# Expert phase: order of the second-half activation split and transposes in groups of one full tile plus a half tile

A Trainium2 kernel in raw Bass, reviewed for correctness before it was run.

## The reference

~~~python
import jax, jax.numpy as jnp
from jax import lax
import numpy as np
D_MODEL = 1024
BATCH = 1
SEQ = 2048
DEPTH = 1
MIX_WIDTH = D_MODEL
GLA_HEADS = 4
GLA_DV = (MIX_WIDTH // 2) // GLA_HEADS
GLA_DK = GLA_DV // 2
GLA_GATE_RANK = 16
GLA_GATE_NORM = 16.0
GLA_CHUNK = 16
RET_HEADS = 4
RET_DK = (MIX_WIDTH // 2) // RET_HEADS
RET_DV = RET_DK
RET_CHUNK = 128
ROPE_BASE = 10000.0
N_EXPERTS = 32
TOP_K = 4
D_EXPERT = D_MODEL
SWIGLU_LIMIT = 7.0
SWIGLU_ALPHA = 1.702
EPS = 1e-6
GLA_QK = GLA_HEADS * GLA_DK
GLA_VW = GLA_HEADS * GLA_DV
RET_QK = RET_HEADS * RET_DK
RET_VW = RET_HEADS * RET_DV
MIX_IN = 2 * GLA_QK + 2 * GLA_VW + GLA_GATE_RANK + 2 * RET_QK + 2 * RET_VW
kernel_name = 'hymba_gla_retnet_moe_adaln'
def rmsnorm(x, w):
    xf = x.astype(jnp.float32)
    y = xf * lax.rsqrt(jnp.mean(xf * xf, axis=-1, keepdims=True) + EPS)
    return (y * w.astype(jnp.float32)).astype(x.dtype)
def layernorm_nobias(x, w):
    xf = x.astype(jnp.float32)
    mu = jnp.mean(xf, axis=-1, keepdims=True)
    var = jnp.mean(jnp.square(xf - mu), axis=-1, keepdims=True)
    return ((xf - mu) * lax.rsqrt(var + EPS) * w.astype(jnp.float32))
def rotary(x, positions):
    half = x.shape[-1] // 2
    inv = ROPE_BASE ** (-jnp.arange(half, dtype=jnp.float32) / half)
    ang = positions.astype(jnp.float32)[..., None] * inv
    cos = jnp.cos(ang)[:, :, None, :]
    sin = jnp.sin(ang)[:, :, None, :]
    x1, x2 = x[..., :half].astype(jnp.float32), x[..., half:].astype(jnp.float32)
    return jnp.concatenate([x1 * cos - x2 * sin, x1 * sin + x2 * cos], axis=-1).astype(x.dtype)
def chunk_state_scan(decay, U):
    def step(S, inp):
        d, u = inp
        return d * S + u, S
    _, prev = lax.scan(step, jnp.zeros_like(U[0]), (decay, U))
    return prev
def gla_chunked(q, k, v, log_a):
    B, S, H, dk = q.shape
    dv = v.shape[-1]
    C = GLA_CHUNK
    N = S // C
    q = q.reshape(B, N, C, H, dk)
    k = k.reshape(B, N, C, H, dk)
    v = v.reshape(B, N, C, H, dv)
    b = jnp.cumsum(log_a.astype(jnp.float32).reshape(B, N, C, H, dk), axis=2)
    causal = jnp.tril(jnp.ones((C, C), dtype=bool))[:, :, None, None]
    diff = b[:, :, :, None] - b[:, :, None, :]
    decay = jnp.exp(jnp.where(causal, diff, -jnp.inf))
    A = jnp.einsum('bntshd,bnshd->bnhts', decay * q[:, :, :, None], k)
    o_intra = jnp.einsum('bnhts,bnshv->bnthv', A, v)
    b_last = b[:, :, -1]
    k_up = k * jnp.exp(b_last[:, :, None] - b)
    U = jnp.einsum('bnshd,bnshv->nbhdv', k_up, v).astype(jnp.float32)
    chunk_decay = jnp.exp(b_last).transpose(1, 0, 2, 3)[..., None]
    S_prev = chunk_state_scan(chunk_decay, U)
    o_inter = jnp.einsum('bnthd,nbhdv->bnthv', q * jnp.exp(b), S_prev)
    return (o_intra + o_inter).reshape(B, S, H, dv)
def retention_chunked(q, k, v, log_gamma):
    B, S, H, dk = q.shape
    dv = v.shape[-1]
    C = RET_CHUNK
    N = S // C
    q = q.reshape(B, N, C, H, dk)
    k = k.reshape(B, N, C, H, dk)
    v = v.reshape(B, N, C, H, dv)
    idx = jnp.arange(C, dtype=jnp.float32)
    rel = idx[:, None] - idx[None, :]
    Dmask = jnp.where((rel >= 0)[None], jnp.exp(rel[None] * log_gamma[:, None, None]), 0.0)
    scores = jnp.einsum('bnthd,bnshd->bnhts', q, k) * Dmask
    o_intra = jnp.einsum('bnhts,bnshv->bnthv', scores, v)
    xi = jnp.exp((idx + 1.0)[:, None] * log_gamma[None, :])
    zeta = jnp.exp((C - 1.0 - idx)[:, None] * log_gamma[None, :])
    U = jnp.einsum('bnshd,bnshv->nbhdv', k * zeta[None, None, :, :, None], v).astype(jnp.float32)
    chunk_decay = jnp.broadcast_to(jnp.exp(C * log_gamma)[None, None, :, None, None], (N, 1, H, 1, 1))
    R_prev = chunk_state_scan(chunk_decay, U)
    o_inter = jnp.einsum('bnthd,nbhdv->bnthv', q * xi[None, None, :, :, None], R_prev)
    return (o_intra + o_inter).reshape(B, S, H, dv)
def hybrid_mixer(h, positions, w_in, w_gk2, b_gk, gla_onorm, ret_onorm, w_out):
    B, S, _ = h.shape
    sizes = [GLA_QK, GLA_QK, GLA_VW, GLA_VW, GLA_GATE_RANK, RET_QK, RET_QK, RET_VW, RET_VW]
    cuts = np.cumsum(sizes)[:-1].tolist()
    proj = h @ w_in
    gq, gk, gv, gg, glr, rq, rk, rv, rg = jnp.split(proj, cuts, axis=-1)
    gq = gq.reshape(B, S, GLA_HEADS, GLA_DK) * (GLA_DK ** -0.5)
    gk = gk.reshape(B, S, GLA_HEADS, GLA_DK)
    gv = gv.reshape(B, S, GLA_HEADS, GLA_DV)
    log_a = jax.nn.log_sigmoid((glr @ w_gk2 + b_gk).astype(jnp.float32)) / GLA_GATE_NORM
    log_a = log_a.reshape(B, S, GLA_HEADS, GLA_DK)
    o_gla = gla_chunked(gq, gk, gv, log_a)
    o_gla = rmsnorm(o_gla.astype(jnp.float32), gla_onorm) * jax.nn.silu(gg.reshape(B, S, GLA_HEADS, GLA_DV).astype(jnp.float32))
    log_gamma = jnp.log(1.0 - jnp.exp2(-5.0 - jnp.arange(RET_HEADS, dtype=jnp.float32)))
    rq = rotary(rq.reshape(B, S, RET_HEADS, RET_DK), positions)
    rk = rotary(rk.reshape(B, S, RET_HEADS, RET_DK), positions) * (RET_DK ** -0.5)
    rv = rv.reshape(B, S, RET_HEADS, RET_DV)
    o_ret = retention_chunked(rq, rk, rv, log_gamma)
    o_ret = layernorm_nobias(o_ret, ret_onorm) * jax.nn.silu(rg.reshape(B, S, RET_HEADS, RET_DV).astype(jnp.float32))
    o = jnp.concatenate([o_gla.reshape(B, S, GLA_VW), o_ret.reshape(B, S, RET_VW)], axis=-1).astype(h.dtype)
    return o @ w_out
def moe_ffn(h, w_router, b_router, w_gu, b_gu, w_down, b_down):
    B, S, D = h.shape
    T = B * S
    hf = h.reshape(T, D)
    logits = (hf @ w_router + b_router).astype(jnp.float32)
    top_val, top_idx = lax.top_k(logits, TOP_K)
    weights = jax.nn.softmax(top_val, axis=-1).astype(h.dtype)
    flat_e = top_idx.reshape(-1)
    order = jnp.argsort(flat_e)
    sorted_e = flat_e[order]
    tok = order // TOP_K
    group_sizes = jnp.bincount(flat_e, length=N_EXPERTS).astype(jnp.int32)
    xs = hf[tok]
    gu = lax.ragged_dot(xs, w_gu, group_sizes) + b_gu[sorted_e]
    gate, up = jnp.split(gu, 2, axis=-1)
    gate = jnp.minimum(gate, SWIGLU_LIMIT)
    up = jnp.clip(up, -SWIGLU_LIMIT, SWIGLU_LIMIT)
    act = (up + 1.0) * (gate * jax.nn.sigmoid(SWIGLU_ALPHA * gate))
    out = lax.ragged_dot(act.astype(h.dtype), w_down, group_sizes) + b_down[sorted_e]
    out = out * weights.reshape(-1)[order][:, None]
    y = jnp.zeros((T, D), dtype=out.dtype).at[tok].add(out)
    return y.reshape(B, S, D).astype(h.dtype)
def setup_inputs(seed: int = 0) -> dict:
    key = jax.random.key(seed)
    ks = jax.random.split(key, 24)
    f32 = jnp.float32
    L, D, E, F = DEPTH, D_MODEL, N_EXPERTS, D_EXPERT
    nrm = lambda k, shape, fan: jax.random.normal(k, shape, f32) * (fan ** -0.5)
    x = jax.random.normal(ks[0], (BATCH, SEQ, D), f32)
    c = jax.random.normal(ks[1], (BATCH, D), f32)
    positions = (jnp.arange(SEQ, dtype=jnp.int32)[None, :]
                 + jax.random.randint(ks[2], (BATCH, 1), 0, 1024, dtype=jnp.int32))
    return {
        'x': x,
        'c': c,
        'positions': positions,
        'w_ada': nrm(ks[3], (L, D, 6 * D), D),
        'b_ada': 0.02 * jax.random.normal(ks[4], (L, 6 * D), f32),
        'norm1': 1.0 + 0.05 * jax.random.normal(ks[5], (L, D), f32),
        'w_in': nrm(ks[6], (L, D, MIX_IN), D),
        'w_gk2': nrm(ks[7], (L, GLA_GATE_RANK, GLA_QK), GLA_GATE_RANK),
        'b_gk': 0.1 * jax.random.normal(ks[8], (L, GLA_QK), f32),
        'gla_onorm': 1.0 + 0.05 * jax.random.normal(ks[9], (L, GLA_DV), f32),
        'ret_onorm': 1.0 + 0.05 * jax.random.normal(ks[10], (L, RET_DV), f32),
        'w_out': nrm(ks[11], (L, MIX_WIDTH, D), MIX_WIDTH),
        'norm2': 1.0 + 0.05 * jax.random.normal(ks[12], (L, D), f32),
        'w_router': nrm(ks[13], (L, D, E), D),
        'b_router': 0.01 * jax.random.normal(ks[14], (L, E), f32),
        'w_gu': nrm(ks[15], (L, E, D, 2 * F), D),
        'b_gu': 0.02 * jax.random.normal(ks[16], (L, E, 2 * F), f32),
        'w_down': nrm(ks[17], (L, E, F, D), F),
        'b_down': 0.02 * jax.random.normal(ks[18], (L, E, D), f32),
        'norm_f': 1.0 + 0.05 * jax.random.normal(ks[19], (D,), f32),
    }
def reference(x, c, positions, w_ada, b_ada, norm1, w_in, w_gk2, b_gk, gla_onorm, ret_onorm,
              w_out, norm2, w_router, b_router, w_gu, b_gu, w_down, b_down, norm_f):
    for l in range(DEPTH):
        mod = jax.nn.silu(c) @ w_ada[l] + b_ada[l]
        sh1, sc1, g1, sh2, sc2, g2 = jnp.split(mod[:, None, :], 6, axis=-1)
        h = rmsnorm(x, norm1[l]) * (1.0 + sc1) + sh1
        x = x + g1 * hybrid_mixer(h, positions, w_in[l], w_gk2[l], b_gk[l],
                                  gla_onorm[l], ret_onorm[l], w_out[l])
        h = rmsnorm(x, norm2[l]) * (1.0 + sc2) + sh2
        x = x + g2 * moe_ffn(h, w_router[l], b_router[l], w_gu[l], b_gu[l], w_down[l], b_down[l])
    return rmsnorm(x, norm_f)
_drawn_inputs = setup_inputs
def setup_inputs(seed=0):
    import zlib
    import numpy as np
    out = dict(_drawn_inputs(seed))
    spreads = {}
    factors = {'b_router': 2.673, 'b_gu': 6.905, 'b_down': 8.0}
    for name, (base, spread) in spreads.items():
        noise = np.random.default_rng([zlib.crc32(name.encode()), seed]).standard_normal(out[name].shape)
        drawn = base * np.exp(spread * noise) if base else spread * noise
        out[name] = __import__('jax').numpy.asarray(drawn.astype(out[name].dtype))
    for name, factor in factors.items():
        out[name] = (out[name] * factor).astype(out[name].dtype)
    return out
~~~

## The kernel before

This version passed the check below.

Parts that the change does not touch are left out, as marked.

~~~python
from contextlib import ExitStack
import numpy as np
import concourse.bass as bass
from concourse import mybir
P = 128
F32 = mybir.dt.float32
F32R = mybir.dt.float32r
I32 = mybir.dt.int32
ALU = mybir.AluOpType
ACT = mybir.ActivationFunctionType
AX_X = mybir.AxisListType.X
D = 1024
S = 2048
NT = S // P
KD = D // P
N = 512
EPS = 1e-6
GH, GDK, GDV, RANK = 4, 64, 128, 16
RH, RDK = 4, 128
GATE_NORM = 16.0
SUB = 32
ROPE_BASE = 10000.0
PROJ = 3584
NC_IN = PROJ // N
GLR = 1536
C_GQ, C_GK, C_GV, C_GG = 0, 256, 512, 1024
C_RQ, C_RK, C_RV, C_RG = 1536, 2048, 2560, 3072
E = 32
TOPK = 4
GT = 3
HALF, HR = GT, P // 2
SLOTS = GT + 1
HALF_BIT = 4
ROWS = S + P
PLACES = E * NT
NG = (S * TOPK - E) // (GT * P) + E
PIECES = 4
SK = KD // PIECES
RAW = 2 * PIECES
FIELDS = 7
LIMIT = 7.0
SIG = 1.702
def w_in_column(chunk):
    return chunk * N + (RANK if chunk * N >= GLR else 0)
class Kit:
    def __init__(self, nc, ctx, phase):
        self.nc, self.ctx, self.phase, self.signals = nc, ctx, phase, []
    def sb(self, name, shape, dt=F32):
        return self.ctx.enter_context(self.nc.sbuf_tensor(f"{self.phase}_{name}", shape, dt))
    def ps(self, name, shape):
        return self.ctx.enter_context(self.nc.psum_tensor(f"{self.phase}_bank_{name}", shape, F32))
    def sem(self, name):
        self.signals.append(self.nc.alloc_semaphore(f"{self.phase}_{name}"))
# ... lines 54 to 128 left out
CONST_AT = constants()[1]
CONST_SHARED = CONST_AT["inv_freq"][0]
GAMMA_TILE = [float(np.exp(P * np.log(1.0 - 2.0 ** (-5.0 - h)))) for h in range(RH)]
def modulation_programs(nc, k, A, keep):
    FIRST, ORDER = 4, (0, 2, 1, 3)
    HK = KD // 2
# ... lines 135 to 262 left out
def projection_programs(nc, k, A, keep):
    HT = NT // 2
    CHUNKS, QUARTERS = 2 * NC_IN, 4
    QROWS = KD // QUARTERS
    raw = keep["w_raw"]
    hhi, hlo = (k.sb(n, [P, KD, HT, P], F32R) for n in ("h_hi", "h_lo"))
    MODS, PIECES = 4, 2
# ... lines 270 to 289 left out
    HALF = RDK // 2
# ... lines 291 to 296 left out
    TWO_PI = 2 * np.pi
# ... lines 298 to 300 left out
    MAGIC = 12582912.0
# ... lines 302 to 305 left out
    C_SILU, C_Q, C_K, C_V = (C_GG // N, C_RG // N), C_RQ // N, C_RK // N, C_RV // N
    C_POST = (C_Q, C_K, C_V)
# ... lines 308 to 708 left out
def phase_mixer(nc, k, A, keep):
    FROM = CONST_AT["sum_to"][0]
    own_const = k.sb("const", [P, sum(w for _, w in CONST_AT.values()) - FROM])
    PAIR = GH // 2
    NSUB = P // SUB
    kcols = [SUB * (i + 1) for i in range(NSUB)]
    kfrom = [sum(kcols[:i]) for i in range(NSUB)]
    KW = sum(kcols)
    MOST_EXP = float(np.exp(80.0))
    GV, GG, RK, RV, RG = (n * N for n in range(5))
# ... lines 719 to 736 left out
    R = k.sb("ret_state", [P, RH, RDK])
# ... lines 738 to 1122 left out
def routing_programs(nc, k, A, keep):
# ... lines 1124 to 1174 left out
    NOWHERE = 3.0e38
# ... lines 1176 to 1284 left out
    def vector(dve):
# ... lines 1286 to 1289 left out
        SETUP, BEFORE, PER = own.n + 1, 15, 25
# ... lines 1291 to 1415 left out
        fin(nc.vector.tensor_tensor(col[:, 5:6], number, of_cumg, ALU.subtract))
        fin(nc.vector.tensor_scalar(col[:, 5:6], col[:, 5:6], float(GT), None, ALU.mult))
        fin(nc.vector.tensor_tensor(col[:, 6:7], of_full, col[:, 5:6], ALU.subtract))
        fin(nc.vector.tensor_scalar(table[:, 1:2], col[:, 6:7], float(GT), 0.0, ALU.min, ALU.max))
        one = sel[:, 0:1]
        fin(nc.vector.tensor_scalar(one, col[:, 6:7], 1.0, None, ALU.is_equal))
        fin(nc.vector.scalar_tensor_tensor(out=one, in0=col[:, 5:6], scalar=0.0, in1=one, op0=ALU.is_gt, op1=ALU.mult))
        fin(nc.vector.scalar_tensor_tensor(out=table[:, 1:2], in0=col[:, 6:7], scalar=GT + 1.0, in1=table[:, 1:2],
                                           op0=ALU.is_equal, op1=ALU.subtract))
        fin(nc.vector.tensor_tensor(table[:, 1:2], one, table[:, 1:2], ALU.subtract))
# ... lines 1426 to 1523 left out
def expert_programs(nc, k, A, keep):
    const = keep["const"]
    NCH, NGU = 6, 4
    raw = pieces_of(keep["raw"])
    whi, wlo = ([keep["first"][:, part], keep["split"][:, part]] for part in range(2))
    ahi, alo = k.sb("a_hi", [P, SLOTS, KD, P], F32R), k.sb("a_lo", [P, GT, KD, P], F32R)
    bias = k.sb("bias", [P, 2 * D])
    g2 = k.sb("g2", [P, D])
# ... lines 1532 to 1536 left out
    half_lo, half_gu = k.sb("half_lo", [HR, N]), k.sb("half_gate_up", [HR, N])
    rec = k.sb("rec", [P, PLACES + GT, 2], I32)
    next_token, token, share = k.sb("next_token", [P, SLOTS], I32), k.sb("token", [P, SLOTS], I32), k.sb("share", [P, SLOTS + 1])
    table = k.sb("table", [1, FIELDS * (NG + 2)], I32)
# ... lines 1541 to 1556 left out
    MOST_GATE = SIG * LIMIT / (1.0 + np.exp(-SIG * LIMIT))
    def weighted_at(c, t):
        if t == HALF:
            return half_gu[:] if c == NGU + 1 else act_row[0:HR, HALF]
        return gu[:, 1] if c == NGU + 1 and t == 0 else act_row[:, t]
    def bank(c, t):
        return c % 2 if t == 0 else t + 1
    def column(c):
        return (c % 2) * D + (c // 2) * N
    EXPERT, TILES, BEFORE, PLACE, COUNT, TOTAL, HALVES = range(FIELDS)
    WORD = 1 << 23
# ... lines 1568 to 1577 left out
    class Group:
        def __init__(self, eng, g):
# ... lines 1580 to 1582 left out
            self.U = self.T + self.H
            self.half_at = self.T * self.H
            self.before = (self.word >> 6) & 255
            self.g = g
# ... lines 1587 to 1604 left out
    def sync(sp):
# ... lines 1606 to 1620 left out
        with sp.Fori(0, NG) as g:
            with sp.If(count > g):
                G = Group(sp, g)
# ... lines 1624 to 1637 left out
    def gpsimd(pool):
# ... lines 1639 to 1645 left out
        pool.wait_ge(rec_in, 16)
        nc.gpsimd.tensor_copy(next_token[:, 0:GT], rec[:, 0:GT, 0]).then_inc(next_set, 1)
        pool.wait_ge(next_set, 1)
        pool.sem_inc(wait_carrier, 1)
# ... lines 1650 to 1656 left out
        first = full_tiles(load_word(pool, 0))
        for t in range(1, GT):
            with pool.If(first > t):
                fetch_tile(t)
# ... lines 1661 to 1674 left out
        with pool.Fori(0, NG) as g:
            with pool.If(count > g):
                G = Group(pool, g)
                next_word = load_word(pool, g + 1)
                with pool.If(G.nT > 0):
                    pool.wait_ge(tx_done, G.before + G.U + 1)
                    pool.sem_inc(wait_carrier, 1)
                    place = place_in(next_word)
                    nc.gpsimd.tensor_copy(next_token[:, 0:GT], rec[:, bass.ds(place, GT), 0]).then_inc(next_set, 1)
                    place = place_in(next_word, G.nT)
                    nc.gpsimd.tensor_copy(next_token[:, HALF:SLOTS], rec[:, bass.ds(place, 1), 0]).then_inc(next_set, 1)
                    pool.wait_ge(next_set, g * 2 + 4)
                    pool.sem_inc(wait_carrier, 1)
                    for t in range(GT):
                        with pool.If(G.nT > t):
                            fetch_tile(t)
# ... lines 1691 to 1697 left out
                place = place_in(G.word)
                nc.gpsimd.tensor_copy(token[:, 0:GT], rec[:, bass.ds(place, GT), 0]).then_inc(token_set, 1)
                nc.gpsimd.tensor_copy(share[:, 0:GT], rec[:].bitcast(F32)[:, bass.ds(place, GT), 1]).then_inc(share_set, 1)
                place = place_in(G.word, G.T)
                nc.gpsimd.tensor_copy(token[:, HALF:SLOTS], rec[:, bass.ds(place, 1), 0]).then_inc(token_set, 1)
                nc.gpsimd.tensor_copy(share[:, HALF:SLOTS], rec[:].bitcast(F32)[:, bass.ds(place, 1), 1]).then_inc(share_set, 1)
                pool.wait_ge(token_set, g * 2 + 2)
                pool.sem_inc(wait_carrier, 1)
                for c in (NGU, NGU + 1):
                    for t in range(SLOTS):
                        with pool.If(G.has(t)):
# ... lines 1709 to 1711 left out
                            pool.indirect_dma_start(
                                out=keep["y"][c - NGU],
                                out_offset=bass.IndirectOffsetOnAxis(ap=token[0:rows, t:t + 1], axis=0),
                                in_=weighted_at(c, t), in_offset=None, compute_op=ALU.add).then_inc(y_out[c - NGU], 16)
    def scalar(act):
        act.wait_ge(rows_left, LEFT)
        listed = keep["places"].rearrange("(p q) c -> p q c", p=P)
        act.dma_start(rec[:, 0:GT], listed[:, 0:GT]).then_inc(rec_in, 16)
        for s in raw_in:
            act.sem_inc(s, 16)
# ... lines 1722 to 1735 left out
        act.wait_ge(rows_in, 16)
        act.dma_start(rec[:, GT:PLACES], listed[:, GT:PLACES]).then_inc(rest_in, 16)
        rows_hi(0, 0)
        act.wait_ge(word_set, 1)
        count = field(act, 0, COUNT, NG)
        with act.Fori(0, NG) as g:
            with act.If(count > g):
                G = Group(act, g)
# ... lines 1744 to 1755 left out
                def own_half_hi(after):
                    with act.If(G.half_at == after):
                        rows_hi(G.turn(HALF), HALF)
                for n in range(PIECES, 2 * PIECES + PIECES // 2):
                    if n % 2 == 0 and n // 2 - 1 <= GT:
                        t = n // 2 - 1
                        if t < GT:
                            own_rows_hi(t)
                        own_half_hi(t)
# ... lines 1765 to 1785 left out
                for n in range(5 * PIECES + PIECES // 2, 6 * PIECES):
                    weights_hi(g, n, G.chunks_before(NGU))
                for t in range(1, SLOTS):
                    with act.If(G.has(t)):
                        activations_hi(1, t)
                for half in range(2):
                    with act.If(nT > 0):
                        for n in range(half * PIECES // 2, (half + 1) * PIECES // 2):
                            weights_hi(g + 1, n, G.chunks_before(NGU + 1))
                act.nop()
    def vector(dve):
        dve.wait_ge(rows_left, LEFT)
        dve.wait_ge(keep["table_t"], 3)
        own = Steps(dve, word_step)
        own(nc.vector.tensor_copy(table[:].rearrange("o (g f) -> o f g", f=FIELDS),
                                  keep["fields"].rearrange("o (f g) -> o f g", f=FIELDS)))
        fields = table[:].rearrange("o (g f) -> o g f", f=FIELDS)
        one, made = fields[:, 0:NG + 1], word[:].unsqueeze(2)
        own(nc.vector.scalar_tensor_tensor(out=made, in0=fields[:, 1:NG + 2, TILES:TILES + 1], scalar=8.0,
                                           in1=one[:, :, TILES:TILES + 1], op0=ALU.mult, op1=ALU.add))
        own(nc.vector.scalar_tensor_tensor(out=made, in0=one[:, :, BEFORE:BEFORE + 1], scalar=64.0, in1=made,
                                           op0=ALU.mult, op1=ALU.add))
        nc.vector.scalar_tensor_tensor(out=made, in0=one[:, :, PLACE:PLACE + 1], scalar=16384.0, in1=made,
                                       op0=ALU.mult, op1=ALU.add).then_inc(word_set, 1)
        dve.wait_ge(word_set, 1)
        def weights_lo(g, n):
            dve.wait_ge(hi_done, g * (PIECES * NCH) + n + 1)
            c, j = n // PIECES, n % PIECES
            rows = slice(j * SK, (j + 1) * SK)
            nc.vector.tensor_tensor(wlo[c % 2][:, rows], raw[:, n % RAW], whi[c % 2][:, rows],
                                    ALU.subtract).then_inc(lo_done, 1)
        def rows_lo(turn, t):
            n = HR if t == HALF else P
            for b in range(2):
                dve.wait_ge(xhi_done, turn * 2 + (b + 1))
                at = slice(4 * b, 4 * b + 4)
                out = xhi[:, t, at, HR:P] if t == HALF else xlo[:, t, at]
                nc.vector.tensor_tensor(out, tx[:, b, :, 0:n], xhi[:, t, at, 0:n], ALU.subtract).then_inc(xlo_done, 1)
        def join(G, c):
            dve.wait_ge(mm_done, G.chunk_tile(c, HALF))
            lo = acc[HR:P, bank(c, HALF)]
            if c < NGU:
                ins = nc.vector.tensor_tensor(half_lo[:], lo, bias[HR:P, column(c):column(c) + N], ALU.add)
            else:
                ins = nc.vector.tensor_copy(half_lo[:], lo)
            ins.then_inc(half_step, 1)
            dve.wait_ge(half_step, G.halves * 8 + (c + 1 if c < NGU else 2 * c - 3))
        def gate_bias(G, g, q, t):
            c = 2 * q
            if t == HALF:
                if q == 0:
                    dve.wait_ge(y_out[1], G.landed(0))
                    dve.wait_ge(act_done, G.before * 2 + 1)
                else:
                    dve.wait_ge(act_done, G.pair_tile(0, HALF))
                join(G, c)
                nc.vector.tensor_tensor(half_gu[:], acc[0:HR, bank(c, t)], half_lo[:], ALU.add).then_inc(read_done, 1)
                return
            if q == 0 and t == 0:
                dve.wait_ge(bias_in, (g + 1) * 16)
            if q == 0 and t == 1:
                dve.wait_ge(y_out[1], G.landed(0))
            if q == 0 and t < 2:
                dve.wait_ge(act_done, G.before * 2 + 1)
            elif t < 2:
                dve.wait_ge(act_done, G.before * 2 + G.U + 1)
            else:
                dve.wait_ge(sg_done, G.pair_tile(q, t - 2) - 1)
            dve.wait_ge(mm_done, G.chunk_tile(c, t))
            nc.vector.tensor_tensor(gu[:, t % 2], acc[:, bank(c, t)], bias[:, column(c):column(c) + N],
                                    ALU.add).then_inc(read_done, 1)
        def up_times_gate(G, q, t):
            c, u = 2 * q + 1, t % 2
            if t == HALF:
                dve.wait_ge(sg_done, G.pair_tile(q, t) - 1)
                join(G, c)
                nc.vector.scalar_tensor_tensor(out=half_gu[:], in0=acc[0:HR, bank(c, t)], scalar=1.0, in1=half_lo[:],
                                               op0=ALU.add, op1=ALU.add).then_inc(read_done, 1)
                dve.wait_ge(read_done, G.chunk_tile(c, t))
                nc.vector.tensor_scalar(half_gu[:], half_gu[:], LIMIT + 1.0, 1.0 - LIMIT, ALU.min, ALU.max
                                        ).then_inc(clip_step, 1)
                dve.wait_ge(clip_step, G.pair_tile(q, t) - 1)
                nc.vector.scalar_tensor_tensor(out=act_row[0:HR, t], in0=act_row[0:HR, t], scalar=float(MOST_GATE),
                                               in1=half_gu[:], op0=ALU.min, op1=ALU.mult).then_inc(act_done, 1)
                return
            dve.wait_ge(mm_done, G.chunk_tile(c, t))
            if t < 2:
                dve.wait_ge(sg_done, G.before * 2 + G.U * (q + 1))
            else:
                dve.wait_ge(act_done, G.pair_tile(q, t - 2))
            nc.vector.scalar_tensor_tensor(out=gu[:, u], in0=acc[:, bank(c, t)], scalar=1.0,
                                           in1=bias[:, column(c):column(c) + N], op0=ALU.add,
                                           op1=ALU.add).then_inc(read_done, 1)
            dve.wait_ge(read_done, G.chunk_tile(c, t))
            nc.vector.tensor_scalar(gu[:, u], gu[:, u], LIMIT + 1.0, 1.0 - LIMIT, ALU.min, ALU.max).then_inc(clip_step, 1)
            dve.wait_ge(clip_step, G.pair_tile(q, t) - 1)
            nc.vector.scalar_tensor_tensor(out=act_row[:, t], in0=act_row[:, t], scalar=float(MOST_GATE),
                                           in1=gu[:, u], op0=ALU.min, op1=ALU.mult).then_inc(act_done, 1)
        for b in range(2):
            dve.wait_ge(xhi_done, b + 1)
            nc.vector.tensor_tensor(xlo[:, 0, 4 * b:4 * b + 4], tx[:, b], xhi[:, 0, 4 * b:4 * b + 4],
                                    ALU.subtract).then_inc(xlo_done, 1)
        keep["first_weights_rest"]()
        dve.wait_ge(g2_in, 16)
        nc.vector.tensor_scalar(g2[:], g2[:], 1.0 / SIG, None, ALU.mult).then_inc(g2_set, 1)
        dve.wait_ge(g2_set, 1)
        count = field(dve, 0, COUNT, NG)
        with dve.Fori(0, NG) as g:
            with dve.If(count > g):
                G = Group(dve, g)
                G.halves = field(dve, g, HALVES, E)
                nT = G.nT
                def activations_lo(q, t):
                    s = slice(4 * q, 4 * q + 4)
                    dve.wait_ge(ahi_done, G.pair_tile(q, t) - 1)
                    out, n = (ahi[:, t, s, HR:P], HR) if t == HALF else (alo[:, t, s], P)
                    nc.vector.tensor_tensor(out, ta[:, :, 0:n], ahi[:, t, s, 0:n], ALU.subtract).then_inc(alo_done, 1)
                def weigh(c, t):
                    cols = slice((c - NGU) * N, (c - NGU + 1) * N)
                    if t == HALF:
                        join(G, c)
                        nc.vector.tensor_tensor(half_lo[:], acc[0:HR, bank(c, t)], half_lo[:], ALU.add).then_inc(half_step, 1)
                        dve.wait_ge(half_step, G.halves * 8 + 2 * (c - 1))
                        nc.vector.scalar_tensor_tensor(out=weighted_at(c, t), in0=half_lo[:], scalar=share[0:HR, t:t + 1],
                                                       in1=g2[0:HR, cols], op0=ALU.mult, op1=ALU.mult).then_inc(read_done, 1)
                        return
                    dve.wait_ge(mm_done, G.chunk_tile(c, t))
                    if c == NGU and t == 0:
                        dve.wait_ge(share_set, G.g * 2 + 2)
                    if c == NGU + 1 and t == 0:
                        dve.wait_ge(y_out[1], G.landed(0))
                    if c == NGU + 1 and t == 1:
                        dve.wait_ge(y_out[0], G.landed(G.U))
                    nc.vector.scalar_tensor_tensor(
                        out=weighted_at(c, t), in0=acc[:, bank(c, t)],
                        scalar=share[:, t:t + 1],
                        in1=g2[:, cols], op0=ALU.mult, op1=ALU.mult).then_inc(read_done, 1)
                def own_rows_lo(t):
                    with dve.If(G.T > t):
                        rows_lo(G.turn(t), t)
                def own_half_lo(after):
                    with dve.If(G.half_at == after):
                        rows_lo(G.turn(HALF), HALF)
                for c in range(NGU):
                    for n in range(PIECES):
                        if c == 0 and n % 2 == 0:
                            own_rows_lo(n // 2 + 1)
                            own_half_lo(n // 2 + 1)
                        weights_lo(g, PIECES * (c + 1) + n)
                    if c == 0:
                        own_half_lo(GT)
                    for t in range(SLOTS):
                        with dve.If(G.has(t)):
                            if c == 2:
                                activations_lo(0, t)
                            if c % 2 == 0:
                                gate_bias(G, g, c // 2, t)
                            else:
                                up_times_gate(G, c // 2, t)
                activations_lo(1, 0)
                for n in range(5 * PIECES, 5 * PIECES + PIECES // 2):
                    weights_lo(g, n)
                with dve.If(nT > 0):
                    rows_lo(G.before + G.U, 0)
                for n in range(5 * PIECES + PIECES // 2, 6 * PIECES):
                    weights_lo(g, n)
                for t in range(1, GT):
                    with dve.If(G.T > t):
                        activations_lo(1, t)
                        weigh(NGU, t - 1)
                with dve.If(G.H > 0):
                    activations_lo(1, HALF)
                for t in range(GT):
                    with dve.If(G.T == t + 1):
                        weigh(NGU, t)
                with dve.If(G.H > 0):
                    weigh(NGU, HALF)
                with dve.If(nT > 0):
                    for n in range(PIECES):
                        weights_lo(g + 1, n)
                for t in range(SLOTS):
                    with dve.If(G.has(t)):
                        weigh(NGU + 1, t)
                dve.nop()
    def tensor(pe):
        ident = const("ident")
        def rows(t):
            for s in range(KD):
                mm = nc.tensor.transpose(tx[:, s // 4, s % 4], xs[:, t, s * P:(s + 1) * P], ident)
            mm.then_inc(tx_done, 1)
        def activations(G, q, t):
            pe.wait_ge(act_done, G.pair_tile(q, t))
            pe.wait_ge(alo_done, G.pair_tile(q, t) - 1)
            for s in range(4):
                mm = nc.tensor.transpose(ta[:, s], act_row[:, t, s * P:(s + 1) * P], ident)
            mm.then_inc(ta_done, 1)
        pe.sem_inc(xlo_done, 2)
        pe.wait_ge(rows_left, LEFT)
        pe.wait_ge(rows_in, 16)
        pe.wait_ge(xlo_done, 2)
        rows(0)
        pe.wait_ge(word_set, 1)
        pe.wait_ge(pad_set, 3)
        count = field(pe, 0, COUNT, NG)
        with pe.Fori(0, NG) as g:
            with pe.If(count > g):
                G = Group(pe, g)
                nT = G.nT
                def next_row():
                    with pe.If(nT > 0):
                        pe.wait_ge(rows_in, (G.before + G.U + G.nT) * 16)
                        pe.wait_ge(xlo_done, (G.before + G.U) * 2 + 2)
                        rows(0)
                def own_half(after):
                    with pe.If(G.half_at == after):
                        pe.wait_ge(rows_in, (G.before + G.U) * 16)
                        pe.wait_ge(xlo_done, G.turn(HALF) * 2 + 2)
                        rows(HALF)
                def own_rows(t):
                    with pe.If(G.T > t):
                        pe.wait_ge(rows_in, (G.before + G.T) * 16)
                        pe.wait_ge(xlo_done, G.turn(t) * 2 + 2)
                        rows(t)
                for c in range(NCH):
                    pe.wait_ge(lo_done, G.pieces(PIECES * c + 1))
                    for t in range(SLOTS):
                        with pe.If(G.has(t)):
                            if c == 0:
                                pe.wait_ge(xlo_done, G.turn(t) * 2 + 4)
                            if t > 0:
                                pe.wait_ge(read_done, G.chunk_tile(c - 1, t) if c else G.chunks_before(0))
                            elif c >= 2:
                                pe.wait_ge(read_done, G.chunk_tile(c - 2, 0))
                            a_hi, a_lo = (xhi, xlo) if c < NGU else (ahi, alo)
                            for s in range(KD):
                                if s and s % SK == 0:
                                    mm.then_inc(mm_piece[s // SK - 1], 1)
                                    if t == 0:
                                        pe.wait_ge(lo_done, G.pieces(PIECES * c + s // SK + 1))
                                if c == 2 and s == KD - 1:
                                    activations(G, 0, t)
                                if c == NGU - 1 and t == 1 and s == KD - 1:
                                    activations(G, 1, 0)
                                if c == NGU - 1 and t == HALF and s == KD - 1:
                                    with pe.If(G.T < 2):
                                        activations(G, 1, 0)
                                if c == NGU and t == 0:
                                    if s == 0:
                                        pe.wait_ge(alo_done, G.before * 2 + G.U + 1)
                                    if s == KD // 2:
                                        with pe.If(G.U < 2):
                                            activations(G, 1, t)
                                        next_row()
                                if c == NGU and s == KD // 2:
                                    pe.wait_ge(alo_done, G.pair_tile(1, t))
                                    if t + 1 < GT:
                                        with pe.If(G.T > t + 1):
                                            activations(G, 1, t + 1)
                                    if t < GT:
                                        with pe.If(G.half_at == t + 1):
                                            activations(G, 1, HALF)
                                if c == 0 and s == 1 and t < GT:
                                    if t + 1 < GT:
                                        own_rows(t + 1)
                                    own_half(t + 1)
                                out, w_hi, w_lo = acc[:, bank(c, t)], whi[c % 2][:, s], wlo[c % 2][:, s]
                                if t == HALF:
                                    nc.tensor.matmul(out, a_hi[:, t, s], w_hi, start=(s == 0), stop=False)
                                    mm = nc.tensor.matmul(out, a_hi[:, t, s], w_lo, start=False, stop=(s == KD - 1))
                                else:
                                    mm = split_product(nc, out, a_hi[:, t, s], a_lo[:, t, s], w_hi, w_lo, s == 0,
                                                       s == KD - 1)
                            mm.then_inc(mm_done, 1)
                pe.wait_ge(read_done, G.chunk_tile(NGU, 0))
                pe.nop()
    keep["y_out"], keep["warm"], keep["finish_carrier"] = y_out, share[:, SLOTS:], wait_carrier
    keep["expert_homes"] = xs, bias, act_row, gu, g2
    keep["y_rows_added"] = lambda eng: field(eng, 0, TOTAL, NG * SLOTS)
    return sync, gpsimd, scalar, vector, tensor
def finish_programs(nc, k, A, keep):
    const, y_out, y_rows = keep["const"], keep["y_out"], keep["y_rows_added"]
    xs, bias, act_row, gu, g2 = keep["expert_homes"]
    homes = [keep["raw"][:, i // 4, 2 * (i % 4):2 * (i % 4) + 2].rearrange("p s n -> p (s n)") for i in range(8)]
    homes += [xs[:, t] for t in range(SLOTS)] + [bias[:, j * D:(j + 1) * D] for j in range(2)]
    homes += [act_row[:, 2 * j:2 * j + 2].rearrange("p s n -> p (s n)") for j in range(2)]
    y, nf, squares = homes, g2[:], gu[:, 0].bitcast(mybir.dt.bfloat16)
    ssq, rms, rinv = (gu[:, 1, j * NT:(j + 1) * NT] for j in range(3))
    nf_in, sq_done, rms_done, inv_done, done, out_done, warmed = k.sems(
        "nf_in sq_done rms_done inv_done done out_done warmed")
    y_in = [k.sem(f"y_in{i}") for i in range(NT)]
    y_t = [a.rearrange("(t p) n -> p t n", p=P) for a in keep["y"]]
    out_t = keep["out"].rearrange("o (t p) d -> p (o t) d", p=P)
    warm = keep["warm"]
    BEHIND = 4
    EARLY = 8 + SLOTS + 2
    def sync(sp):
        total = y_rows(sp)
        def load(half, i):
            sp.dma_start(y[i][:, half * N:(half + 1) * N], y_t[half][:, i]).then_inc(y_in[i], 16)
        sp.wait_ge(y_out[0], total * 16 + 16)
        sp.sem_inc(keep["finish_carrier"], 1)
        for i in range(EARLY):
            load(0, i)
        sp.wait_ge(y_out[1], total * 16 + 16)
        sp.sem_inc(keep["finish_carrier"], 1)
        for i in range(NT):
            if i >= EARLY:
                load(0, i)
            load(1, i)
            if i == 0:
                sp.dma_start(nf, A["norm_f"].partition_broadcast(P)).then_inc(nf_in, 16)
    def scalar(act):
        nc.scalar.activation(warm, const("eps"), ACT.Sqrt).then_inc(warmed, 1)
        act.wait_ge(warmed, 1)
        def store(i):
            act.wait_ge(done, i + 1)
            act.dma_start(out_t[:, i], y[i]).then_inc(out_done, 16)
        for i in range(NT):
            act.wait_ge(y_in[i], 32)
            nc.scalar.activation(squares, y[i], ACT.Square, accum_out=ssq[:, i:i + 1]).then_inc(sq_done, 1)
            act.wait_ge(sq_done, i + 1)
            nc.scalar.activation(rms[:, i:i + 1], ssq[:, i:i + 1], ACT.Sqrt, scale=1.0 / D,
                                 bias=const("eps")).then_inc(rms_done, 1)
            if i >= BEHIND:
                store(i - BEHIND)
        for i in range(NT - BEHIND, NT):
            store(i)
        act.wait_ge(out_done, NT * 16)
    def vector(dve):
        dve.wait_ge(nf_in, 16)
        for i in range(NT):
            dve.wait_ge(rms_done, i + 1)
            nc.vector.reciprocal(rinv[:, i:i + 1], rms[:, i:i + 1]).then_inc(inv_done, 1)
            dve.wait_ge(inv_done, i + 1)
            nc.vector.scalar_tensor_tensor(out=y[i], in0=y[i], scalar=rinv[:, i:i + 1], in1=nf,
                                           op0=ALU.mult, op1=ALU.mult).then_inc(done, 1)
    return sync, scalar, vector
def phase_tokens(nc, k, A, keep):
    keep["rows_left"], keep["table_step"] = k.sems("rows_left table_step")
    with ExitStack() as ctx:
        kr = Kit(nc, ctx, "rou")
        route = routing_programs(nc, kr, A, keep)
    k.signals += kr.signals
    expert = expert_programs(nc, k, A, keep)
    finish = finish_programs(nc, k, A, keep)
    with nc.Block() as block:
        @block.sync
        def _(sp):
            route[0](sp)
            expert[0](sp)
            finish[0](sp)
        @block.gpsimd
        def _(pool):
            route[1](pool)
            expert[1](pool)
        @block.scalar
        def _(act):
            route[2](act)
            expert[2](act)
            finish[1](act)
        @block.vector
        def _(dve):
            route[3](dve)
            expert[3](dve)
            finish[2](dve)
        @block.tensor
        def _(pe):
            route[4](pe)
            expert[4](pe)
def program(nc, A, out):
    def dram(name, shape, dt=F32):
        return nc.dram_tensor(name, shape, dt, kind="Internal").ap()
    with ExitStack() as ctx:
        k = Kit(nc, ctx, "keep")
        keep = {"mods": dram("mods", (P, 4, D))}
        keep["proj"] = dram("proj", (S, PROJ))
        keep["o"] = dram("mixed", (S + P, D))
        keep["h2"] = dram("h2_rows", (ROWS, D))
        keep["y"] = [dram(f"y_rows{half}", (ROWS, N)) for half in range(2)]
        keep["places"] = dram("places", (P * PLACES, 2), I32)
        keep["const_all"] = k.sb("const", [P, CONST_SHARED])
        keep["const"] = lambda name: keep["const_all"][:, CONST_AT[name][0]:sum(CONST_AT[name])]
        keep["out"] = out
        def run(phase):
            with ExitStack() as c:
                k = Kit(nc, c, phase.__name__[6:9])
                phase(nc, k, A, keep)
                k.clear_sems()
        keep["glr"] = dram("low_rank", (2 * RANK, S))
        with ExitStack() as mixing:
            with ExitStack() as early:
                ke = Kit(nc, early, "early")
                keep["A1"], keep["sh1"] = ke.sb("A1", [P, D]), ke.sb("sh1", [P, D])
                keep["silu"] = ke.sb("silu", [P, KD])
                keep["xi_zeta"] = ke.sb("xi_zeta", [P, 2 * RH])
                keep["sin"], keep["cos"] = (ke.sb(n, [P, NT, RDK // 2]) for n in ("sin", "cos"))
                keep["x"], keep["w_raw"] = ke.sb("x", [P, 2, D]), ke.sb("w_raw", [P, 2, KD, N])
                keep["zero"], keep["zero_out"] = ke.sb("zero", [P, P]), ke.sem("zero_out")
                keep["ssq"], keep["rs"] = ke.sb("ssq", [P, 2]), ke.sb("rms", [P, 2])
                keep["x_in"] = [ke.sem(f"x_in{s}") for s in range(2)]
                keep["raw_in"] = [ke.sem(f"raw_in{s}") for s in range(2)]
                keep["rinv"] = ke.sb("rinv", [P, 2])
                keep["pos_i"], keep["inv_freq"] = keep["zero"][0:NT].bitcast(I32), ke.sb("inv_freq", [P, RDK // 2])
                run(phase_entry)
                ke.clear_sems()
            kw = Kit(nc, mixing, "weights")
            keep["raw"] = kw.sb("raw", [P, 2, KD, N])
            keep["split"] = kw.sb("split", [P, 4, KD, N], F32R)
            run(phase_mixer)
            keep["first"] = kw.sb("first", [P, 2, KD, N], F32R)
            run(phase_tokens)
_INS = ['x', 'c', 'positions', 'w_ada', 'b_ada', 'norm1', 'w_in', 'w_gk2', 'b_gk', 'gla_onorm', 'ret_onorm', 'w_out',
        'norm2', 'w_router', 'b_router', 'w_gu', 'b_gu', 'w_down', 'b_down', 'norm_f']
def kernel(**inputs):
# ... lines 2200 to 2204 left out
    A = {n: nc.dram_tensor("in_" + n, a.shape, mybir.dt.from_np(a.dtype), kind="ExternalInput").ap()
         for n, a in arrays.items()}
    out = nc.dram_tensor("out", (1, S, D), F32, kind="ExternalOutput").ap()
# ... lines 2208 to 2211 left out
~~~

## The change

In a group with one full tile and a half tile, tensor used to stop in the middle of the first down-projection chunk until the half tile's activation row was ready, and vector produced tile 0's low part only after finishing that half tile. The change lets vector make tile 0's low part as soon as its own up-times-gate step is done, ahead of the half tile's. On the tensor side, the half tile's transposes move from the middle of tile 0's chunk to just before its last step. Tile 0's matmuls can then run while vector finishes the half tile; all other group shapes keep their old order.

~~~diff
--- before.py
+++ after.py
@@ -1934,16 +1934,20 @@
                         weights_lo(g, PIECES * (c + 1) + n)
                     if c == 0:
                         own_half_lo(GT)
                     for t in range(SLOTS):
+                        if c == NGU - 1 and t == 1:
+                            with dve.If(G.half_at == 1):
+                                activations_lo(1, 0)
                         with dve.If(G.has(t)):
                             if c == 2:
                                 activations_lo(0, t)
                             if c % 2 == 0:
                                 gate_bias(G, g, c // 2, t)
                             else:
                                 up_times_gate(G, c // 2, t)
-                activations_lo(1, 0)
+                with dve.If(G.half_at != 1):
+                    activations_lo(1, 0)
                 for n in range(5 * PIECES, 5 * PIECES + PIECES // 2):
                     weights_lo(g, n)
                 with dve.If(nT > 0):
                     rows_lo(G.before + G.U, 0)
@@ -2040,11 +2044,14 @@
                                     pe.wait_ge(alo_done, G.pair_tile(1, t))
                                     if t + 1 < GT:
                                         with pe.If(G.T > t + 1):
                                             activations(G, 1, t + 1)
-                                    if t < GT:
+                                    if 0 < t < GT:
                                         with pe.If(G.half_at == t + 1):
                                             activations(G, 1, HALF)
+                                if c == NGU and t == 0 and s == KD - 1:
+                                    with pe.If(G.half_at == 1):
+                                        activations(G, 1, HALF)
                                 if c == 0 and s == 1 and t < GT:
                                     if t + 1 < GT:
                                         own_rows(t + 1)
                                     own_half(t + 1)
~~~

## The check

The check is the build for the chip, then a run in the instruction-level simulator with its race detector on. The run must end, and the outputs must be finite and agree with the reference within bounds. The ways it can end:

A. it passes
B. a data race: two accesses to the same memory (SBUF, PSUM or DRAM) that nothing orders, a PSUM bank conflict among them
C. a semaphore race: a wait that different increments can meet, or an increment or clear that is not ordered with a wait and can change what the wait sees
D. deadlock or hang: instructions wait on each other for ever, whether the build finds the cycle, the simulator stops, or the run times out
E. NaN or inf turns up in an output or on the way
F. wrong values: finite, but they differ from the reference by more than the check allows
G. a read of memory that was never written or still holds another tile's data, or an access out of bounds
H. the build refuses the kernel: no space, an operand or instruction that the hardware rules do not allow, or a check of the builder such as low-precision accumulation
I. the chip stops the program with an error

## The review, before the run

**Which groups change.** `self.half_at = self.T * self.H`, and `activations_lo(1, 0)` had no condition in the kernel before, so T is at least 1. Then `half_at == 1` means T=1, H=1, U=2. On vector, `== 1` and `!= 1` are complementary, so `activations_lo(1, 0)` runs exactly once per group. On tensor, `0 < t < GT` keeps `half_at` 2 and 3, and the new block covers 1, so the half's transposes are also issued once.

**Counts.** The waits fit `pair_tile(q,t)` = 2·before + U·q + index + 2. They also fit `alo_done` and `act_done` starting one ahead, and `ahi_done`, `sg_done` and `clip_step` starting at zero. With before=0 and U=2, tile (1,0) is 4 and (1,HALF) is 5. `alo_done` still rises in the order (0,0), (0,HALF), (1,0), (1,HALF). The moved step touches no `read_done`, `clip_step`, `half_step` or `act_done`, so those sequences are unchanged.

**Deadlock, the main risk.** Vector now waits for `ahi_done` ≥ 3 before `up_times_gate(G, 1, HALF)`.
- That needs scalar's (1,0) step, which needs tensor's `activations(G, 1, 0)`. For T<2 tensor issues it at chunk 3, HALF, s=7.
- Tensor there waits for `act_done` ≥ 4, given by `up_times_gate(G, 1, 0)` just before the new block, and `alo_done` ≥ 3, met by the q=0 tiles in chunk 2.
- Tensor reaches that point on `read_done` for (2,HALF), from `gate_bias`, and on chunk 3 low weights made while c=2. Neither needs the half's up step.
- The sigmoid of (1,HALF) is already done, because `up_times_gate(G, 1, 0)` waits for `G.before * 2 + G.U * (q + 1)`.
- Tensor then ends chunk 3 HALF and enters chunk 4 tile 0. That waits only for `read_done` of (2,0), chunk 4 low weights made before c=3's tile loop, `alo_done` ≥ 3 then ≥ 4, and, if `nT > 0`, `next_row()`'s `rows_in` and `xlo_done`, which do not need the half's up step.
- At s=7 it waits for `act_done` ≥ 5, which vector reaches after `join` sees `mm_done` of (3,HALF), already issued.
- Vector's later `activations_lo(1, HALF)` comes before both `weigh` calls, and the transposes it needs precede `mm_done` of (4,0). No cycle.
- Even if scalar splits chunk 5 weights or the next row before its (1,0) step, those need only tensor progress that does not depend on the half's up step.

**PSUM `ta`.** Tensor writes (1,0); scalar reads; vector reads after `ahi_done`; tensor overwrites only after `pe.wait_ge(alo_done, G.pair_tile(q, t) - 1)`, which is 4. Ordered.

**`acc` banks.** The half uses bank 4. Chunk 4 HALF waits for `read_done` of (3,HALF) explicitly, so nothing relied on the old order. Chunk 4 tile 0 is in bank 0, apart from `ta`.

**`alo[:, 0, 4:8]`.** Its last reader is the previous group's chunk 5. Vector writes after `mm_done` of this group's (3,0), later in tensor's order. Tensor reads it at s=4 after `alo_done` ≥ 4.

**`act_row`.** `weigh(NGU, 0)` and `weigh(NGU, HALF)` overwrite rows after `mm_done` of their chunk 4 tiles; both sets of transposes come earlier in tensor order.

**Piece signals.** s=7 is not a multiple of SK=2, and `activations` has its own local `mm`, so `mm_piece` and `mm_done` attach to the same matmuls as before.

**Accumulation.** Transposes to `ta` inside an open `acc` group already occur; the bank differs, so clearing written-bits there does not touch the sum. Operands and arithmetic are unchanged, so no numeric change, NaN or unwritten read follows.

**Least trust.** Scalar's body before its (1,0) step is only partly shown. A wait there on the half's chunk 3 `read_done` or its (1,HALF) `act_done`, say for a bias reload, would close a cycle with the new vector order. The same holds if sync reloaded bias before the chunk 5 weights and scalar needed those first; the two-chunk raw ring makes that placement unlikely. Second is `G.half_at != 1`: the visible code compares registers only with `>`, `<` and `==`, though not-equal is an ordinary branch condition.

Chances: A 88, B 2, C 1, D 5, E 0.5, F 1, G 0.5, H 2, I 0.

Forecast: A

## The result

The version passed the check. It also gave the right result on a Trainium2 chip.

## An earlier try

An earlier version of this change deadlocked:

~~~text
DeadlockException: Deadlock detected!
simulate(): machine quiescent with 7 timeline(s) still parked — deadlock:
  core 0 I-10586: parked on SemWait { wait: SyncWait { sync_type: semaphore, id: 162, ant_name: Some("tok_ahi_done"), wait_mode: sem_ge_reg, wait_value: None, wait_reg: Some("DVE_tmp_10583") }, receive_overhead_ns: 7 }
  core 0 I-12579: parked on SemWait { wait: SyncWait { sync_type: semaphore, id: 163, ant_name: Some("tok_alo_done"), wait_mode: sem_ge_reg, wait_value: None, wait_reg: Some("PE_tmp_12574") }, receive_overhead_ns: 12 }
  core 0 I-13155: parked on SemWait { wait: SyncWait { sync_type: semaphore, id: 156, ant_name: Some("tok_lo_done"), wait_mode: sem_ge_reg, wait_value: None, wait_reg: Some("SP_tmp_7457") }, receive_overhead_ns: 0 }
  core 0 I-13317: parked on DeviceAcquire { device: Engine { engine: DVE, component: WAIT_STAGE }, role: OTHER, parts: DeviceParts { mask: 65535, mode: 0 } }
  core 0 I-8133: parked on SemWait { wait: SyncWait { sync_type: semaphore, id: 158, ant_name: Some("tok_read_done"), wait_mode: sem_ge_reg, wait_value: None, wait_reg: Some("Pool_tmp_8130") }, receive_overhead_ns: 8 }
[cut]
~~~

From that version to this one:

~~~diff
--- before.py
+++ after.py
@@ -1939,19 +1939,19 @@
                             with dve.If(G.half_at == 1):
                                 activations_lo(1, 0)
                         with dve.If(G.has(t)):
                             if c == 2:
                                 activations_lo(0, t)
                             if c % 2 == 0:
                                 gate_bias(G, g, c // 2, t)
                             else:
                                 up_times_gate(G, c // 2, t)
-                with dve.If(G.T + G.half_at != 2):
+                with dve.If(G.half_at != 1):
                     activations_lo(1, 0)
                 for n in range(5 * PIECES, 5 * PIECES + PIECES // 2):
                     weights_lo(g, n)
                 with dve.If(nT > 0):
                     rows_lo(G.before + G.U, 0)
                 for n in range(5 * PIECES + PIECES // 2, 6 * PIECES):
                     weights_lo(g, n)
                 for t in range(1, GT):
                     with dve.If(G.T > t):
~~~

## Which parts matter

Each of these was run through the same check:

- the change without its part at lines 1938 to 1938 (from `with dve.If(G.has(t)):`) of the kernel before: deadlocked ("DeadlockException: Deadlock detected! / simulate(): machine quiescent with 7 timeline(s) still parked — deadlock: /   core 0 I-10627: parked on SemWait { wait: SyncWait { sync_type: semaphore, id: 162, ant_name: Some("tok_ahi_done"), wait_mode: sem_ge_reg, wait_value: None, wait_reg: Some("DVE_tmp_10624") }, receive_overhead_ns: 7 }")
- the change without its part at lines 1945 to 1945 (from `activations_lo(1, 0)`) of the kernel before: failed with a data race ("RaceCondition: Single-core race (core 0) / WRITE(tok_a_lo) without proper synchronization with prior op READ(tok_a_lo) which is PE instruction #5578, but this WRITE is only synchronized with PE instructions through #5549. / Prior Instruction I-12513 :  PE Matmult out=[dt.float32@tok_bank_acc_set:[[2560, 128], [1, 512]]] in=[dt.float32r@weights_first_set+3072:[[8192, 128], [1, 512]], dt.float32r@tok_a_lo_set+768:[[3072, 128], [1, 128]]] start_tensor_calc=False stop_tensor_calc=False tile_size=(128, 128) tile_position=(0, 0) ")
- the change without its part at lines 2044 to 2047 (from `if t < GT:`) of the kernel before: passed the check

## Why

**Each group makes tile 0's second low part exactly once.** `with dve.If(G.half_at == 1):` guards the early copy of `activations_lo(1, 0)` and `with dve.If(G.half_at != 1):` the later one. `half_at` is `self.T * self.H`, so the early copy is for T=1, H=1 only. The runs show that the early block and the later guard are both needed, and that a later guard which is not the complement of the early one deadlocked; the early block without its guard was not run.

- **Neither copy, by a loose guard (earlier try).** It used `G.T + G.half_at != 2`. That sum is 2 for T=1, H=1 (1+1) and also for T=2, H=0 (2+0). The second shape has no early copy, so it lost the step. Take `before`=0 and `alo_done` one ahead, as the visible waits suggest: two q=0 steps bring it to 3. In tensor's order, `pe.wait_ge(alo_done, G.pair_tile(1, t))` in chunk 4, tile 0, s=4 asks for 4 and comes ahead of `activations(G, 1, t + 1)`. In vector's order the skipped step comes ahead of `activations_lo(1, t)`, which waits for `ahi_done`. So vector waits for scalar's split, scalar for tensor's transposes, and tensor for an increment that was never issued. The message parks DVE on `tok_ahi_done` and PE on `tok_alo_done`, which fits; it does not name the group.
- **Neither copy, for T=1, H=1.** Without the early block the run deadlocked, with DVE again on `tok_ahi_done`. By the code, vector stands in `activations_lo(1, HALF)`, after the skipped step. Tensor stands at the s=4 wait, ahead of the half's transposes at `s == KD - 1`. Only the first parked line is printed.
- **Both copies.** Without the later guard the detector reported a write of `tok_a_lo` against a PE read. The offsets place the read: 768 is tile 0, s=6 (6×128), and 3072 in `weights_first` is `whi[0][:, 6]` (6×512). `alo` is read only for `c >= NGU`, so this is chunk 4. The second copy's `ahi_done` wait is already met, so nothing holds its write of `4:8` behind those matmuls.

**The early wait on vector closes no cycle.** Ahead of the half's up step, vector now waits for `ahi_done` ≥ 3. Tensor's `activations(G, 1, 0)` stands at chunk 3, HALF, s=7. It needs `act_done` ≥ 4, which `up_times_gate(G, 1, 0)` gives just ahead of the new block, and `alo_done` ≥ 3. Neither needs the half's up step of chunk 3. Had the block been placed ahead of tile 0's up step, vector would have waited for transposes of a row it had not yet made (not run).

**`ta` is reused safely.** The half's transposes wait for `pe.wait_ge(alo_done, G.pair_tile(q, t) - 1)`, here 4, so vector has finished reading tile 0's transposes. They go to `ta`, not to the open sum in `acc`.

**The tensor move is not needed to pass this check.** With its part left out the version still passed. At s=4 the half's transposes would wait for `act_done` ≥ 5, which vector reaches after its early step. The move only lets s=4 to s=6 run before that wait.

**Not settled.** No timing is shown, so the gain is open. The runs show that T=1, H=1 groups occurred, and by the code T=2, H=0 groups too; nothing shows that `half_at` 2 or 3 occurred. The tensor move with vector's old order was not run. Scalar's lines ahead of its (1, 0) step are left out; the pass shows only that they formed no cycle with these inputs.

## On a chip

This version also gave the right result on a Trainium2 chip, so no fault of order showed there in that run. Both runs leave open the group shapes that other routing would produce, because the code branches on `G.T` and `G.half_at` from the inputs, and no chip timing is shown. By the Trainium skill's PSUM page a bank conflict raises an error and is not arbitrated, so `ta` and `acc` depend on these semaphore waits on the chip as well.

## The review in hindsight

The forecast was right. The step that decided it was the first: "`== 1` and `!= 1` are complementary, so `activations_lo(1, 0)` runs exactly once per group." The earlier try and two of the left-out-part runs fail by breaking exactly this, with none or two copies in some group shape. The trace with numbers (`ahi_done` ≥ 3, `alo_done` ≥ 3 then 4, `act_done` ≥ 4 then 5) then showed that, in the printed code, vector's earlier wait depends only on work placed ahead of the half's up step of chunk 3.

Its second place of least trust, the `!=` in the guard, was no problem: the earlier try used `!=` as well and reached the simulator. Its first, scalar's lines that are left out, could not be closed from the visible code. The review gave the tensor move and the vector guards similar weight; the run without the move passed, while the runs without the early block and without the later guard failed.

## What to carry to other kernels

When a step moves to an earlier place for some loop shapes only, list every shape and count the copies: the two guards must be exact complements. A sum such as `G.T + G.half_at` can give one value for two shapes; the run with that guard deadlocked. With no copy, a wait on the counting semaphore can starve; a second copy can pass a wait that is already met and race with the readers, as both did here. Then trace the new wait in code order and check that nothing it needs, directly or through other engines, lies behind it on the same engine.
